# A change to a kernel

A Trainium2 kernel in raw Bass. Each change is traced through the code before it is run; then its result is given, and at the end why.

## The inputs

From the reference program:

~~~python
D_MODEL = 1024
BATCH = 1
SEQ = 512
DEPTH = 2
DEC_BATCH = 8
DEC_SEQ = 4
PAST_LEN = 2048
PAGE_SIZE = 128
HEAD_DIM = 64
NSA_W = D_MODEL // 2
GM_W = D_MODEL // 4
POOL_W = D_MODEL // 4
MIX_W = NSA_W + GM_W + POOL_W
N_HEADS = NSA_W // HEAD_DIM
N_KV_HEADS = 2
GROUP = N_HEADS // N_KV_HEADS
CMP_STRIDE = 16
CMP_LEN = 2 * CMP_STRIDE
CMP_HID = HEAD_DIM
SLC_BLOCK = 64
SLC_TOPK = 16
WINDOW = 512
WIN_QB = 128
SLC_QC = 32
FORCE_SCORE = 1.0e4
ROPE_THETA = 10000.0
SCALE = HEAD_DIM ** -0.5
GM_HEADS = GM_W // HEAD_DIM
GM_CHUNK = 128
POOL_GROUPS = 4
POOL_GW = POOL_W // POOL_GROUPS
POOL_WINDOWS = (2, 4, 8, 16)
POOL_HIST = max(POOL_WINDOWS) - 1
D_FF = 256 * ((8 * D_MODEL // 3 + 255) // 256)
ALPHA = (2 * DEPTH) ** 0.25
BETA = (8 * DEPTH) ** -0.25
LN_EPS = 1e-5
Q_W = N_HEADS * HEAD_DIM
KV_W = 2 * N_KV_HEADS * HEAD_DIM
GATE_W = 3 * N_HEADS
N_IN = SPLITS[-1] + POOL_W
kernel_name = 'nsa_gmlp_pool_hybrid_step'
~~~

The reference program's inputs, by name, type and shape:

~~~text
x_prompt: float32 [1, 512, 1024]
x_sample: float32 [8, 4, 1024]
cache_kv_cmp: float32 [2, 160, 128, 2, 2, 64]
cache_kv_slc: float32 [2, 160, 128, 2, 2, 64]
state_kv_win: float32 [2, 8, 512, 2, 2, 64]
state_pool: float32 [2, 8, 15, 256]
page_table: int32 [8, 16]
ln_g: float32 [2, 3, 1024]
ln_b: float32 [2, 3, 1024]
ffn_w_in: float32 [2, 2, 1024, 5632]
ffn_w_out: float32 [2, 2, 2816, 1024]
w_in: float32 [2, 1024, 2072]
w_o: float32 [2, 1024, 1024]
cmp_pe: float32 [2, 2, 32, 64]
cmp_w1: float32 [2, 2, 32, 64, 64]
cmp_w2: float32 [2, 2, 64, 64]
gm_ln_g: float32 [2, 256]
gm_ln_b: float32 [2, 256]
gm_ws: float32 [2, 4, 128, 128]
gm_b: float32 [2, 4, 128]
pool_w: float32 [2, 4, 64, 64]
pool_scale: float32 [2, 256]
~~~

## The kernel

This version passes the check below. Parts that the changes do not touch are left out, as marked.

~~~python
import numpy as np
import concourse.bass as bass
from concourse import mybir
from contextlib import ExitStack
F32 = mybir.dt.float32
FR = mybir.dt.float32r
BF16 = mybir.dt.bfloat16
I32 = mybir.dt.int32
ACT = mybir.ActivationFunctionType
ALU = mybir.AluOpType
X = mybir.AxisListType.X
ds = bass.ds
P = 128
DEPTH, D, DFF = 2, 1024, 2816
TP, B, TS = 512, 8, 4
NS = B * TS
T = TP + NS
TH = T // 2
KD, KF = D // P, DFF // P
PAST, PAGE, NPG = 2048, 128, 16
HD, SCALE = 64, 64 ** -0.5
ALPHA = (2 * DEPTH) ** 0.25
EPS, NEG = 1e-5, -1e30
CW, NCH = 352, 6
# ... lines 25 to 42 left out
NPHYS = B * NPG * 5 // 4
LOT = 8
# ... lines 45 to 49 left out
NWI, NWO, NCR = 50, 22, 18
# ... lines 51 to 57 stand in the diff
               ("wadd", TS), ("nadd", 2 * NS), ("headm", 24), ("selmap", 32), ("band", 4 * 143), ("band0", 4 * 16),
# ... lines 59 to 69 left out
def at(l, per_layer, n):
    return l * per_layer + n
def step(l, steps, name):
    return at(l, len(steps), steps.index(name) + 1)
def build(nc, x_in, wi, wo, cmp_t, slc_k, slc_v, win_k, win_v, win_rows, hist_rows, table, par, consts, tri,
          o_x, o_cmp_p, o_cmp_s, o_slc_p, o_slc_s, o_win_p, o_win_s, o_pool_p, o_pool_s, o_gv):
    ctx = ExitStack()
    sb = lambda n, s, d=F32: ctx.enter_context(nc.sbuf_tensor(n, s, d))
    sem = lambda n: ctx.enter_context(nc.semaphore(n))
    with ctx:
        x = sb("x", [P, KD, T])
        N_R, N_Q, N_K, N_C = KD * T, 4 * TP, 2 * TP, 2 * 4096
# ... lines 82 to 84 left out
        M = sb("M", [P, AT_KC + max(N_KC + N_VC, 4 * T)])
        R = M[:, 0:N_R]
        at_wi = -(-nc.sbuf_base // 32) * 32
        WI = sb("WI", [P, 2, 16, P])
        at_wo = -(-nc.sbuf_base // 32) * 32
        WO = sb("WO", [P, 2, KF * P])
# ... lines 91 to 94 left out
        CR = M[:, N_R + N_Q + N_K:N_R + N_Q + N_K + N_C].rearrange("p (a n) -> p a n", a=2)
        XS = N_R + N_Q + N_K + N_C - 2 * KD * T
# ... lines 97 to 99 left out
        wi_hi = over("wi_hi", [P, 2, 16, P], FR, offset=at_m)
        wo_hi = [over("wo_hi%d" % p, [P, KF * P], FR, offset=at_m + 4 * (XS - (p + 1) * KF * P)) for p in range(2)]
# ... lines 102 to 105 left out
        wi_lo = over("wi_lo", [P, 2, 16, P], FR, offset=at_wi)
        wm_hi = over("wm_hi", [P, 2, 16, P], FR, offset=at_wo)
        wi_first = over("wi_first", [P, 16, P], FR, offset=at_m + 4 * (XS - KF * P))
        wo_lo = over("wo_lo", [P, 2, KF * P], FR, offset=at_wo)
        xs_flat = over("xs", [P, 2 * KD * T + P - NS], FR, offset=at_m + 4 * XS)
        xs = xs_flat[:, 0:2 * KD * T].rearrange("p (a k t) -> p a k t", a=2, k=KD)
        Qblk = sb("Qblk", [P, B, 2, TS, 4])
        hidb = sb("hidb", [HD, 4, 2, P])
        Z = sb("Z", [P, 3264])
# ... lines 115 to 119 left out
        pt_sb = sb("pt_sb", [1, B * NPG], I32)
        PS = ctx.enter_context(nc.psum_tensor("PS", [P, 8, 512], F32))
# ... lines 122 to 129 left out
        sq = Z[:, 0:T]
        mu, rs = Z[:, 2 * T:3 * T], Z[:, 3 * T:4 * T]
        ysum, qsum = Z[:, 4 * T:5 * T], Z[:, 5 * T:6 * T]
# ... lines 133 to 173 left out
        lnp = prm("ln").rearrange("p (s a k) -> p s a k", s=3, a=2)
        w1 = WI[:, 0, :, :]
# ... lines 176 to 178 left out
        x_loaded, x_late, par_loaded, tab_loaded = sem("x_loaded"), sem("x_late"), sem("par_loaded"), sem("tab_loaded")
        con_loaded = sem("con_loaded")
# ... lines 181 to 186 stand in the diff
        sums_ready, stats_ready, var_ready, std_ready = (sem("sums_ready"), sem("stats_ready"), sem("var_ready"),
                                                         sem("std_ready"))
        xn_ready, x_ready = sem("xn_ready"), sem("x_ready")
        pj_ready, pj_freed, acts_done = sem("pj_ready"), sem("pj_freed"), sem("acts_done")
        rope_ready, gvar_ready, gstd_ready, gv_ready = (sem("rope_ready"), sem("gvar_ready"), sem("gstd_ready"),
                                                        sem("gv_ready"))
# ... lines 193 to 204 left out
        ct_ready, ct_done = sem("ct_ready"), sem("ct_done")
        stored, out_stored = sem("stored"), sem("out_stored")
        set_up = sem("set_up")
        wi_rounded, wi_split = sem("wi_rounded"), sem("wi_split")
        wo_rounded, wo_split = sem("wo_rounded"), sem("wo_split")
        wm_rounded, wm_split = sem("wm_rounded"), sem("wm_split")
# ... lines 211 to 217 stand in the diff
        block = ctx.enter_context(nc.Block())
        @block.sync
        def _(sp):
            def load_wi(l, s, p):
                sp.wait_ge(wi_done, at(l, NWI, s + 1))
# ... lines 223 to 228 left out
            def ffn_in(l, bi, first):
                with sp.Fori(first, KF // 2) as i:
                    for p in range(2):
                        load_wi(l, bi + 2 * i + p, p)
# ... lines 233 to 236 left out
            def load_pages(l, first, n, src, p, width):
                with sp.Fori(0, n // LOT) as g:
                    pages = nc.values_load_multi_w_load_instructions(
                        pt_sb[0:1, ds(first + LOT * g, LOT)], engines=[mybir.EngineType.SP],
                        min_val=0, max_val=NPHYS - 1)[1]
                    for j, page in enumerate(pages):
                        sp.dma_start(CR[:, p, ds((LOT * g + j) * width, width)],
# ... lines 244 to 250 stand in the diff
                    for n, page in enumerate(pages):
                        sp.dma_start(CR[:, h, ds((LOT * j + n) * P, P)],
                                     src[ds(l * NPHYS + page, 1), :, :].rearrange("o p n -> p (o n)")
                                     ).then_inc(cr_full[h], 16)
            sp.dma_start(x[:, :, 0:TH], x_in[:, :, 0:TH]).then_inc(x_loaded, 16)
# ... lines 256 to 263 left out
            with sp.Fori(0, DEPTH) as l:
# ... lines 265 to 283 left out
                def load_groups(first, src):
                    with sp.Fori(0, 2) as a:
                        for h in range(2):
                            sp.wait_ge(cr_freed, at(l, NCR, first + 1 + 2 * a + h))
                            own(sp)
                            load_half(l, a, h, src)
# ... lines 290 to 298 left out
                ffn_in(l, KF + 6, 0)
                ffn_out(l, KD + NCH)
# ... lines 301 to 307 stand in the diff
            sp.wait_ge(wi_full[1], 16 * at(DEPTH, NWI // 2, 1))
        @block.gpsimd
        def _(pool):
# ... lines 311 to 313 left out
            pool.drain()
            nc.gpsimd.tensor_tensor(xs_flat[:, 2 * KD * T:2 * KD * T + P - NS], pad, pad, ALU.subtract)
            pool.drain().then_inc(set_up, 1)
            def low_wo(n, p):
# ... lines 318 to 335 stand in the diff
                               pj[0:NS, NT, C_P:C_P + 256]).then_inc(stored, 16)
# ... lines 337 to 347 left out
                        pool.dma_start(ows[:, 508:512, :], pj[0:NS, NT, c0:c0 + 256]).then_inc(stored, 16)
# ... lines 349 to 354 stand in the diff
                                            wm_hi[:, n % 2, :, :].bitcast(F32), ALU.subtract).then_inc(wm_split, 1)
                with pool.Fori(0, KD // 2) as i:
                    for p in range(2):
                        low_wo(at(l, NCH + KD, NCH + p + 1) + 2 * i, p)
            pool.wait_ge(stored, 16 * 11 * DEPTH)
        @block.tensor
        def _(pe):
            def mm(out, lhsT, rhs, start, stop):
                return nc.tensor.matmul(out, lhsT, rhs, start=start, stop=stop, skip_group_check=True)
            def three(out, ws, xk, first, last):
# ... lines 365 to 382 stand in the diff
                    own(pe)
                    for k in range(KD):
                        for side in range(2):
                            for a in range(2):
                                last = three(PS[:, 4 * p + 2 * side + a, 0:TH],
                                             [w[:, p, 8 * side + k, :] for w in (wi_hi, wi_lo)],
# ... lines 389 to 407 stand in the diff
            def ffn_out_3(l, bo):
                y0 = Y_AT[2]
                def products(p, k, a):
                    n = (k >= KH[0]) + (k >= KH[1])
                    hi = h_hi[n][:, k - (0, KH[0], KH[1])[n], :]
                    return three(PS[:, 2 * p + a, 0:TH],
                                 [w[:, k * P:(k + 1) * P] for w in (wo_hi[p], wo_lo[:, p, :])],
                                 [hi[:, a * TH:(a + 1) * TH], h_lo[:, k, a * TH:(a + 1) * TH]],
                                 k == 0, k == KF - 1)
                def begin(i, p):
                    pe.wait_ge(wo_split, at(l, NCH + KD, NCH + p + 1) + 2 * i)
                    pe.wait_ge(y_added, at(l, NY, y0 + p + 1) + 2 * i)
                    own(pe)
                def item(i, p, first=False):
                    begin(i, p)
                    for k in range(KF):
                        if first and k % 2 == 0:
# ... lines 425 to 427 left out
                    last.then_inc(wo_done, 1)
                def last_pair():
                    for a in range(2):
                        for p in range(2):
                            if a == 0:
# ... lines 433 to 439 stand in the diff
                item(0, 0, True)
                item(0, 1)
                with pe.Fori(1, KD // 2 - 1) as i:
# ... lines 443 to 445 left out
            def ffn_out(l, f, bo, beside):
# ... lines 447 to 467 left out
                def last_item(i, p):
                    begin(i, p)
                    beside(i, p, 0)
# ... lines 471 to 477 stand in the diff
                            beside(i, p, 1)
                    pe.drain().then_inc(wo_done, 1)
# ... lines 480 to 486 left out
            def ln_stats(l, s, a):
                pe.wait_ge(sums_ready, at(l, 6, 2 * s + a + 1))
                for i, src in enumerate((ysum, qsum)):
                    mm(PS[:, 4 + 2 * i + a, 0:TH], ones, src[:, a * TH:(a + 1) * TH], True, True).then_inc(stats_ready, 1)
            def project(l):
                def product(p, t, k):
                    return three(PS[:, t, 0:CW],
                                 [xs_flat[:, o:o + P] for o in (k * T + t * P, (KD + k) * T + t * P)],
                                 [w[:, k * CW:(k + 1) * CW] for w in (wo_hi[p], wo_lo[:, p, :])],
                                 k == 0, k == KD - 1)
                def chunk(i, p):
                    pe.wait_ge(wo_split, at(l, NCH + KD, p + 1) + 2 * i)
                    for t in range(5):
                        pe.wait_ge(pj_freed, at(l, 30, 5 * p + t + 1) + 10 * i)
                        for k in range(KD):
                            last = product(p, t, k)
                        last.then_inc(pj_ready, 1)
                    pe.drain().then_inc(wo_done, 1)
                pe.wait_ge(wo_split, at(l, NCH + KD, 1))
                pe.wait_ge(pj_freed, at(l, 30, 5))
                own(pe)
                for a, tiles in ((0, (0, 1)), (1, (2, 3, 4))):
                    for k in range(KD):
                        pe.wait_ge(x_split, at(l, NX, 2 * KD + KD * a + k + 1))
                        for t in tiles:
# ... lines 512 to 518 stand in the diff
                with pe.Fori(1, NCH // 2) as i:
                    for p in range(2):
                        chunk(i, p)
            def rows_to_cols(l):
# ... lines 523 to 525 left out
                for u in range(10):
# ... lines 527 to 530 left out
                    if u < 8:
                        for t in range(NT):
                            if u < 4:
                                src = pj[:, t, u * P:(u + 1) * P]
# ... lines 535 to 583 left out
            def compress_beside(l):
                def beside(i, p, after):
                    base = at(l, 18, 0) + 4 * i
                    if not after:
                        pe.wait_ge(cr_full[p], 16 * (at(l, CR_DMAS, NPG) + NPG * i))
                    for v in (2 * p, 2 * p + 1):
                        if after:
                            compressed(base, v, NC_S)
                        else:
                            pe.wait_ge(cm_freed, base + v + 1)
                            hidden(v)
                    if not after:
                        pe.drain().then_inc(cr_freed, 1)
                return beside
# ... lines 598 to 640 left out
            def win_scores(l):
# ... lines 642 to 648 stand in the diff
                           knew[:, kind, :], True, True)
                for b in range(B):
# ... lines 651 to 664 left out
            def win_values(l):
# ... lines 666 to 672 stand in the diff
                        for j in range(4):
# ... lines 674 to 677 left out
                pe.drain().then_inc(cr_freed, 1)
            def slc_scores(l, n):
                a, h = n // 2, n % 2
# ... lines 681 to 687 stand in the diff
                        k0 = (LOT * j + 4 * q) * P
                        last = mm(PS[32 * j:32 * j + 32, 6 + q, :], Qblk[:, 4 * a + j, :, :, :], CR[:, h, k0:k0 + 512],
                                  True, True)
                    last.then_inc(sk_ready, 1)
                pe.drain().then_inc(cr_freed, 1)
# ... lines 693 to 707 left out
            def slc_values(l, n):
                a, h = n // 2, n % 2
# ... lines 710 to 716 stand in the diff
                    for j in range(4):
                        last = mm(PS[32 * j:32 * j + 32, 5, a * P:(a + 1) * P], WI[:, a, LOT * h + c, 32 * j:32 * j + 32],
                                  CR[:, h, (LOT * j + c) * P:(LOT * j + c + 1) * P], False, h == 1 and c == LOT - 1)
# ... lines 720 to 851 left out
            def mixer_out(l):
# ... lines 853 to 871 left out
                for a in range(2):
                    for q in range(2):
                        if a == 0:
# ... lines 875 to 890 stand in the diff
                compress_pe(l)
                ffn_out(l, 0, 0, compress_beside(l))
# ... lines 893 to 914 left out
# ... lines 915 to 923 stand in the diff
                return nc.scalar.activation(out, in_, func, **kw)
            def round_wi(l, bi, p, i):
                act.wait_ge(wi_full[p], 16 * (at(l, NWI // 2, bi // 2 + 1) + i))
                af(wi_hi[:, p, :, :], WI[:, p, :, :], ACT.Copy).then_inc(wi_rounded, 1)
            def round_wo(l, bo, p, i):
                act.wait_ge(wo_full[p], 16 * (at(l, NWO // 2, bo // 2 + 1) + i))
                af(wo_hi[p][:, :], WO[:, p, :], ACT.Copy).then_inc(wo_rounded, 1)
            def round_first(l, bi):
                act.wait_ge(wi_full[0], 16 * at(l, NWI // 2, bi // 2 + 1))
                af(wi_first[:, :, :], WI[:, 0, :, :], ACT.Copy).then_inc(wi_rounded, 1)
            def ffn_in(l, f, bi):
                def silu(i, p):
                    act.wait_ge(wi_done, at(l, NWI, (KF + 6) * f + p + 3) + 2 * i)
                    act.wait_ge(gu_freed, at(l, 44, 22 * f + p + 1) + 2 * i)
                    af(sil[:, p, :, :], PS[:, 4 * p:4 * p + 2, 0:TH], ACT.Silu).then_inc(sil_ready, 1)
                with act.Fori(0, KF // 2 - 1) as i:
                    for p in range(2):
                        silu(i, p)
                        round_wi(l, bi, p, i + 1)
                silu(KF // 2 - 1, 0)
                if f == 1:
                    round_wo(l, KD + NCH, 0, 0)
                silu(KF // 2 - 1, 1)
# ... lines 947 to 970 left out
            def square_half(l, s, n, k, a):
                act.wait_ge(y_added, at(l, NY, Y_AT[s] + n + 3))
                af(sq[:, a * TH:(a + 1) * TH], x[:, k, a * TH:(a + 1) * TH], ACT.Square).then_inc(sq_ready, 1)
# ... lines 974 to 979 left out
            def squares(l, beside):
# ... lines 981 to 988 left out
                beside(KD // 2 - 1, 1)
            def deviation(l, s, a):
                act.wait_ge(var_ready, at(l, 6, 2 * s + a + 1))
# ... lines 992 to 1006 stand in the diff
                        r = ROWS[t]
                        act.wait_ge(pj_ready, at(l, 30, 5 * p + t + 1) + 10 * i)
                        af(pj[0:r, t, ds(2 * CW * i + CW * p, CW)], PS[0:r, t, 0:CW], ACT.Copy)\
# ... lines 1010 to 1031 left out
            def compress_beside(l):
                def beside(i, p):
                    for v in (2 * p, 2 * p + 1):
                        gelu(at(l, 18, 0) + 4 * i, v, NC_S)
                return beside
# ... lines 1037 to 1095 left out
            def pooling(l):
# ... lines 1097 to 1104 left out
                act.drain()
            act.sem_inc(hid_ready, 1)
            act.sem_inc(x_ready, 1)
            act.sem_inc(sk_freed, 2)
            for a in range(2):
# ... lines 1110 to 1116 stand in the diff
            with act.Fori(0, DEPTH) as l:
# ... lines 1118 to 1131 stand in the diff
                af(grs, gmv[:, :, 1], ACT.Sqrt, bias=cst("eps")).then_inc(gstd_ready, 1)
# ... lines 1133 to 1144 left out
                    AT["slc_turn_1"] + 3: lambda: slc_columns(l, 6), AT["slc_turn_1"] + 4: lambda: slc_columns(l, 7)}
# ... lines 1146 to 1176 stand in the diff
            def settle():
                dve.drain()
            def tt(out, a, b, op):
                return V.tensor_tensor(out, a, b, op)
            def low_first(n):
                dve.wait_ge(wi_rounded, n)
                tt(wi_lo[:, 0, :, :], WI[:, 0, :, :], wi_first[:, :, :].bitcast(F32), ALU.subtract)\
                    .then_inc(first_split, 1)
            def low_wi(l, f, n, p):
                dve.wait_ge(wi_rounded, at(l, 2 * KF, KF * f + 1) + n)
                tt(wi_lo[:, p, :, :], WI[:, p, :, :], wi_hi[:, p, :, :].bitcast(F32), ALU.subtract)\
                    .then_inc(wi_split, 1)
            def ffn_in(l, f):
                def product(i, p):
                    dve.wait_ge(sil_ready, at(l, 44, 22 * f + p + 1) + 2 * i)
                    V.scalar_tensor_tensor(h[:, ds(2 * i + p, 1), :].rearrange("p o (a t) -> p (o a) t", a=2),
                                           sil[:, p, :, :], 0.5, PS[:, 4 * p + 2:4 * p + 4, 0:TH],
                                           ALU.mult, ALU.mult).then_inc(gu_freed, 1)
                with dve.Fori(0, KF // 2 - 1) as i:
                    for p in range(2):
                        product(i, p)
                        low_wi(l, f, 2 * i + p + 2, p)
                for p in range(2):
                    product(KF // 2 - 1, p)
# ... lines 1201 to 1210 left out
            def add_y(l, s, beside=None):
# ... lines 1212 to 1217 stand in the diff
                    if s == 1:
                        dve.wait_ge(y_ready, at(l, KD - 2, p + 1) + 2 * i)
                    else:
                        dve.wait_ge(wo_done, at(l, NWO, (KD + NCH) * (s // 2) + p + 3) + 2 * i)
                    xk = x[:, ds(2 * i + p, 1), :].rearrange("p o t -> p (o t)")
# ... lines 1223 to 1234 left out
                        whole(i, p)
# ... lines 1236 to 1258 stand in the diff
                dve.wait_ge(stats_ready, at(l, 12, 4 * s + 2 * a + 1))
                V.tensor_scalar(m, PS[:, 4 + a, 0:TH], 1.0 / D, None, ALU.mult)
                settle()
                tt(r, m, m, ALU.mult)
# ... lines 1263 to 1276 stand in the diff
                V.reciprocal(r, r)
# ... lines 1278 to 1305 stand in the diff
                    r = ROWS[t]
# ... lines 1307 to 1403 left out
            def compress_beside(l):
                def beside(i, p, after):
                    for v in (2 * p, 2 * p + 1):
                        if after:
                            compressed(at(l, 18, 0) + 4 * i, v, NC_S, 2 * i + p)
                        else:
                            hidden_sum(at(l, 18, 0) + 4 * i, v, P, True)
                return beside
# ... lines 1412 to 1619 left out
            def turn_rows(l):
                dve.drain().then_inc(ct_done, 1)
                for k in range(2):
# ... lines 1623 to 1625 left out
                    dve.drain().then_inc(ct_done, 1)
            for s, n in ((gu_freed, 2), (y_added, 2), (pj_freed, 5), (tr_freed, 2), (cm_freed, 2), (kc_ready, 2)):
                dve.sem_inc(s, n)
            dve.wait_ge(set_up, 1)
            own(dve)
# ... lines 1631 to 1637 stand in the diff
            low_wi(0, 0, 1, 1)
            with dve.Fori(0, DEPTH) as l:
                ffn_in(l, 0)
# ... lines 1641 to 1648 stand in the diff
                compress_prompt(l)
# ... lines 1650 to 1662 left out
                for k in range(KD):
# ... lines 1664 to 1677 stand in the diff
    return r // 32, r // 16 % 2, r // 4 % 4, r % 4
# ... lines 1679 to 1808 left out
~~~

## The check

Each version is built for the chip and then run in the instruction-level simulator with its race detector on. The run must end, and the outputs must be finite and agree with the reference within bounds. A version can fail by a data race, a semaphore race, a deadlock, NaN or inf, wrong values, a read of memory that it has not written, or a refusal by the build. The simulator fills memory that was never written with NaN and refuses most reads of bytes that still belong to an earlier tile. The race detector takes semaphore waits and drains, with what follows from them, as order. Queue order serves between TensorE's matmuls and transposes, except in the row-tile case below; on another engine it does not order a compute instruction's write after an earlier compute instruction's read, whatever the distance. It also counts as data races, when nothing orders them, two engines on one PSUM bank and 32-partition quadrant, reads included; two matmuls from different row tiles of one tiling mode into one bank and quadrant; and two Pool instructions in which different Q7 cores both read or both write the same 16 partitions, the cores being counted from each operand's start partition. A wait on an engine's compute instruction covers its earlier compute instructions. Most reads of SBUF or PSUM bytes last written under another tensor's name are refused, padding included.

## Change 1, to the kernel above

~~~diff
--- before.py
+++ after.py
@@ -51,7 +51,7 @@
 NY, Y_AT = 29, (0, 9, 19)
 NHF, HF_AT = 10, (0, 2, 6)
 NX = 3 * 2 * KD
-CR_DMAS = 4 * NPG + 1 + 2 * 2 * NPG + 2 * 2 * NPG
+CR_DMAS = 4 * NPG + 1 + 2 * NPG + 2 * NPG
 CONST = {}
 _at = 0
 for _n, _w in (("cos", 5 * 32), ("sin", 5 * 32), ("ident", P), ("ones", P), ("cadd", 4 * 31),
@@ -181,6 +181,7 @@
         wi_full = [sem("wi_full0"), sem("wi_full1")]
         wo_full = [sem("wo_full0"), sem("wo_full1")]
         cr_full = [sem("cr_full0"), sem("cr_full1")]
+        cr_late = [sem("cr_late0"), sem("cr_late1")]
         wi_done, wo_done, cr_freed = sem("wi_done"), sem("wo_done"), sem("cr_freed")
         sil_ready, gu_freed = sem("sil_ready"), sem("gu_freed")
         y_ready, y_added, sq_ready = sem("y_ready"), sem("y_added"), sem("sq_ready")
@@ -211,7 +212,7 @@
         cat_rounded, cat_split = sem("cat_rounded"), sem("cat_split")
         h_rounded, h_split = sem("h_rounded"), sem("h_split")
         x_split, first_split = sem("x_split"), sem("first_split")
-        half_ready = sem("half_ready")
+        half_ready, hi_ready = sem("half_ready"), sem("hi_ready")
         waited = sem("waited")
         def own(eng):
             eng.sem_inc(waited, 1)
@@ -244,7 +245,7 @@
                                      src[ds(l * NPHYS + page, 1), :, :].rearrange("o p n -> p (o n)")
                                      ).then_inc(cr_full[p], 16)
             def load_half(l, a, h, src):
-                with sp.Fori(0, 4) as j:
+                with sp.Fori(0, 2) as j:
                     pages = nc.values_load_multi_w_load_instructions(
                         pt_sb[0:1, ds(4 * NPG * a + NPG * j + LOT * h, LOT)], engines=[mybir.EngineType.SP],
                         min_val=0, max_val=NPHYS - 1)[1]
@@ -301,7 +302,7 @@
                 for p in range(2):
                     load_wi(l, NWI + p, p)
             for a in range(2):
-                sp.wait_ge(x_ready, NX * DEPTH + KD * (a + 1) + 1)
+                sp.wait_ge(x_ready, NX * DEPTH - 2 * KD + KD * (a + 1) + 1)
                 own(sp)
                 sp.dma_start(o_x[:, :, a * TH:(a + 1) * TH], x[:, :, a * TH:(a + 1) * TH]).then_inc(out_stored, 16)
             sp.wait_ge(out_stored, 32)
@@ -318,18 +319,34 @@
                 pool.wait_ge(wo_rounded, n)
                 nc.gpsimd.tensor_tensor(wo_lo[:, p, :], WO[:, p, :], wo_hi[p][:, :].bitcast(F32),
                                         ALU.subtract).then_inc(wo_split, 1)
+            def load_groups(l, first, src, a):
+                for h in range(2):
+                    pool.wait_ge(cr_freed, at(l, NCR, first + 1 + 2 * a + h))
+                    own(pool)
+                    with pool.Fori(2, 4) as j:
+                        pages = nc.values_load_multi_w_load_instructions(
+                            pt_sb[0:1, ds(4 * NPG * a + NPG * j + LOT * h, LOT)], engines=[mybir.EngineType.Pool],
+                            min_val=0, max_val=NPHYS - 1)[1]
+                        for n, page in enumerate(pages):
+                            pool.dma_start(CR[:, h, ds((LOT * j + n) * P, P)],
+                                           src[ds(l * NPHYS + page, 1), :, :].rearrange("o p n -> p (o n)")
+                                           ).then_inc(cr_late[h], 16)
+            pool.wait_ge(tab_loaded, 16)
+            own(pool)
             with pool.Fori(0, DEPTH) as l:
-                pool.wait_ge(x_ready, at(l, NX, 2 * KD + 1))
+                pool.wait_ge(x_ready, at(l, NX, 1))
                 own(pool)
                 pool.dma_start(PR[:, :], par[ds(l, 1), :, :].rearrange("o p n -> p (o n)")).then_inc(par_loaded, 16)
-                low_wo(at(l, NCH + KD, 2), 1)
                 with pool.Fori(0, NCH // 2 - 1) as i:
                     for p in range(2):
                         low_wo(at(l, NCH + KD, p + 3) + 2 * i, p)
                 pool.wait_ge(pj_freed, at(l, 30, 30 + 5))
                 own(pool)
+                pool.wait_ge(wo_done, at(l, NWO, KD + NCH + 2))
+                own(pool)
                 lw = lambda t, n: t[ds(l, 1)].rearrange(n)
                 pool.dma_start(lw(o_pool_p, "o s n -> (o s) n"), pj[P - 15:P, NT - 1, C_P:C_P + 256]).then_inc(stored, 16)
+                load_groups(l, B, slc_k, 0)
                 ops = lw(o_pool_s, "o b s n -> (o b) s n")
                 pool.dma_start(ops[:, 0:11, :], lw(hist_rows, "o b s n -> (o b) s n")[:, 4:15, :]).then_inc(stored, 16)
                 pool.dma_start(lw(o_pool_s, "o b s n -> (o b) s n")[:, 11:15, :],
@@ -349,6 +366,9 @@
                 pool.wait_ge(gv_ready, at(l, 1, 1))
                 own(pool)
                 pool.dma_start(lw(o_gv, "o s n -> (o s) n"), pj[0:NS, NT, C_V:C_V + 256]).then_inc(stored, 16)
+                load_groups(l, B, slc_k, 1)
+                for a in range(2):
+                    load_groups(l, B + 6, slc_v, a)
                 for n in range(4):
                     pool.wait_ge(wm_rounded, at(l, 4, n + 1))
                     nc.gpsimd.tensor_tensor(wi_lo[:, n % 2, :, :], WI[:, n % 2, :, :],
@@ -365,18 +385,24 @@
                 for n, (i, j) in enumerate(((0, 0), (0, 1), (1, 0))):
                     r = mm(out, ws[i], xk[j], first and n == 0, last and n == 2)
                 return r
-            def ffn_in(l, f, bi, x_at, between=None):
-                def half(p, a, ws, first=False):
-                    for k in range(KD):
-                        if first:
-                            pe.wait_ge(x_split, at(l, NX, x_at + KD * a + k + 1))
-                        for side in range(2):
-                            last = three(PS[:, 4 * p + 2 * side + a, 0:TH], [w[:, 8 * side + k, :] for w in ws],
-                                         [xs[:, part, k, a * TH:(a + 1) * TH] for part in range(2)],
-                                         k == 0, k == KD - 1)
-                        if first and a == 0 and k == KD // 2 and between:
-                            between()
-                    return last
+            def half(l, p, a, ws, x_at=None, between=None):
+                for k in range(KD):
+                    if x_at is not None:
+                        pe.wait_ge(x_split, at(l, NX, x_at + KD * a + k + 1))
+                    for side in range(2):
+                        last = three(PS[:, 4 * p + 2 * side + a, 0:TH], [w[:, 8 * side + k, :] for w in ws],
+                                     [xs[:, part, k, a * TH:(a + 1) * TH] for part in range(2)],
+                                     k == 0, k == KD - 1)
+                    if between and k == 1:
+                        between()
+                return last
+            w_first = [wi_first, wi_lo[:, 0, :, :]]
+            def first_half(l, f, x_at, between=None):
+                pe.wait_ge(first_split, at(l, 2, f + 1))
+                pe.wait_ge(gu_freed, at(l, 44, 22 * f + 1))
+                own(pe)
+                half(l, 0, 0, w_first, x_at, between)
+            def ffn_in(l, f, x_at):
                 def item(n, p):
                     pe.wait_ge(wi_split, at(l, 2 * (KF - 1), (KF - 1) * f) + n)
                     pe.wait_ge(gu_freed, at(l, 44, 22 * f + 1) + n)
@@ -389,19 +415,13 @@
                                              [xs[:, part, k, a * TH:(a + 1) * TH] for part in range(2)],
                                              k == 0, k == KD - 1)
                     last.then_inc(wi_done, 1)
-                def first_pair():
-                    w0, w1 = [wi_first, wi_lo[:, 0, :, :]], [w[:, 1, :, :] for w in (wi_hi, wi_lo)]
-                    pe.wait_ge(first_split, at(l, 2, f + 1))
-                    pe.wait_ge(gu_freed, at(l, 44, 22 * f + 1))
-                    own(pe)
-                    half(0, 0, w0, True)
-                    pe.wait_ge(wi_split, at(l, 2 * (KF - 1), (KF - 1) * f + 1))
-                    pe.wait_ge(gu_freed, at(l, 44, 22 * f + 2))
-                    own(pe)
-                    half(1, 0, w1)
-                    half(0, 1, w0, True).then_inc(wi_done, 1)
-                    half(1, 1, w1).then_inc(wi_done, 1)
-                first_pair()
+                w1 = [w[:, 1, :, :] for w in (wi_hi, wi_lo)]
+                pe.wait_ge(wi_split, at(l, 2 * (KF - 1), (KF - 1) * f + 1))
+                pe.wait_ge(gu_freed, at(l, 44, 22 * f + 2))
+                own(pe)
+                half(l, 1, 0, w1)
+                half(l, 0, 1, w_first, x_at).then_inc(wi_done, 1)
+                half(l, 1, 1, w1).then_inc(wi_done, 1)
                 with pe.Fori(0, (KF - 2) // 4) as i:
                     for q in range(4):
                         item(4 * i + q + 2, q % 2)
@@ -433,7 +453,7 @@
                                 begin(KD // 2 - 1, p)
                             for k in range(KF):
                                 last = products(p, k, a)
-                                if (a, p, k) == (1, 0, KF // 2):
+                                if (a, p, k) == (1, 0, 4):
                                     ln_stats(l, 2, 0)
                             last.then_inc(half_ready, 1)
                     pe.drain().then_inc(wo_done, 2)
@@ -471,7 +491,7 @@
                     for a in range(2):
                         for k in range(KF):
                             last = product(p, k, a)
-                            if (a, k) == (1, KF // 2):
+                            if (a, k) == (1, 2):
                                 ln_stats(l, 0, 0)
                         last.then_inc(half_ready, 1)
                         if a == 0:
@@ -512,7 +532,7 @@
                             last = product(0, t, k)
                             if k == KD - 1:
                                 last.then_inc(pj_ready, 1)
-                        if a == 0 and k == KD // 2:
+                        if a == 0 and k == 1:
                             ln_stats(l, 0, 1)
                 pe.drain().then_inc(wo_done, 1)
                 chunk(0, 1)
@@ -642,7 +662,7 @@
                 pe.wait_ge(sk_freed, at(l, 8, 8 + 2))
                 pe.wait_ge(sm_dve, step(l, DVE_STEPS, "masked"))
                 own(pe)
-                pe.wait_ge(cr_full[0], 16 * at(l, CR_DMAS, 8 * NPG + 1))
+                pe.wait_ge(cr_full[0], 16 * at(l, CR_DMAS, 6 * NPG + 1))
                 for a in range(2):
                     for kind in range(2):
                         mm(PS[:, 5, 64 * kind + 32 * a:64 * kind + 32 * a + 32], Qblk[:, 4 * a:4 * a + 4, :, :, :],
@@ -666,7 +686,7 @@
                 c0 = C_KV + 512 + P
                 pe.wait_ge(sm_act, step(l, ACT_STEPS, "win_columns"))
                 own(pe)
-                pe.wait_ge(cr_full[1], 16 * at(l, CR_DMAS, 8 * NPG + 1))
+                pe.wait_ge(cr_full[1], 16 * at(l, CR_DMAS, 6 * NPG + 1))
                 for a in range(2):
                     mm(PS[:, 5, a * P:(a + 1) * P], new_pT[:, 0, a, :], pj[0:NS, NT, c0:c0 + P], True, False)
                     for c in range(NW):
@@ -681,7 +701,8 @@
                 if n == 0:
                     pe.wait_ge(sm_toact, step(l, TO_ACT_STEPS, "cp_scores"))
                     own(pe)
-                pe.wait_ge(cr_full[h], 16 * at(l, CR_DMAS, 4 * NPG + 2 * NPG * (a + 1)))
+                pe.wait_ge(cr_full[h], 16 * at(l, CR_DMAS, 4 * NPG + NPG * (a + 1)))
+                pe.wait_ge(cr_late[h], 16 * at(l, 4 * NPG, NPG * (a + 1)))
                 for q in range(2):
                     pe.wait_ge(sk_freed, at(l, 8, 2 * n + q + 1))
                     for j in range(4):
@@ -710,7 +731,8 @@
                 c0 = C_KV + 256 + P
                 pe.wait_ge(sm_act, step(l, ACT_STEPS, "slc_columns_7" if a else "new_columns"))
                 own(pe)
-                pe.wait_ge(cr_full[h], 16 * at(l, CR_DMAS, 8 * NPG + 1 + 2 * NPG * (a + 1)))
+                pe.wait_ge(cr_full[h], 16 * at(l, CR_DMAS, 6 * NPG + 1 + NPG * (a + 1)))
+                pe.wait_ge(cr_late[h], 16 * at(l, 4 * NPG, 2 * NPG + NPG * (a + 1)))
                 if h == 0:
                     mm(PS[:, 5, a * P:(a + 1) * P], new_pT[:, 1, a, :], pj[0:NS, NT, c0:c0 + P], True, False)
                 for c in range(LOT):
@@ -875,16 +897,17 @@
                             begin(n, q)
                         for k in range(KD):
                             last = products(n, q, k, a)
+                            if (a, q, k) == (1, 0, 3):
+                                ln_stats(l, 1, 0)
                         last.then_inc(half_ready, 1)
-                        if (a, q) == (1, 0):
-                            ln_stats(l, 1, 0)
                 pe.drain().then_inc(wi_done, 1)
             pe.sem_inc(wi_done, 2)
             pe.sem_inc(w2_ready, 2)
             pe.sem_inc(wo_done, 2)
             pe.sem_inc(cr_freed, 2)
+            first_half(0, 0, 0)
             with pe.Fori(0, DEPTH) as l:
-                ffn_in(l, 0, 0, 0)
+                ffn_in(l, 0, 0)
                 pe.wait_ge(con_loaded, 32)
                 pe.wait_ge(set_up, 1)
                 own(pe)
@@ -915,9 +938,10 @@
                 pooling(l)
                 turn_rows(l)
                 mixer_out(l)
-                ffn_in(l, 1, KF + 6, 4 * KD, lambda: ln_stats(l, 1, 1))
+                first_half(l, 1, 4 * KD, lambda: ln_stats(l, 1, 1))
+                ffn_in(l, 1, 4 * KD)
                 ffn_out_3(l, KD + NCH)
-                ln_stats(l, 2, 1)
+                first_half(l, 2, 6 * KD, lambda: ln_stats(l, 2, 1))
         @block.scalar
         def _(act):
             def af(out, in_, func, **kw):
@@ -992,15 +1016,53 @@
                 r = rs[:, a * TH:(a + 1) * TH]
                 af(r, r, ACT.Sqrt, bias=cst("eps")).then_inc(std_ready, 1)
                 act.wait_ge(par_loaded, 16 * at(l, 1, 1))
-            def normalised(l, s, a):
+            def rounded(l, s, a, k):
+                act.wait_ge(xn_ready, at(l, NX, 2 * KD * s + KD * a + k + 1))
+                sl = slice(a * TH, (a + 1) * TH)
+                af(xs[:, 0, k, sl], x[:, k, sl], ACT.Identity, bias=lnp[:, s, 1, k:k + 1]).then_inc(hi_ready, 1)
+            def shifted(l, s, a, k):
+                act.wait_ge(x_split, at(l, NX, 2 * KD * (s + 1) + KD * a + k + 1))
+                xk = x[:, k, a * TH:(a + 1) * TH]
+                af(xk, xk, ACT.Identity, bias=lnp[:, s, 1, k:k + 1]).then_inc(x_ready, 1)
+            def ln(l, s):
+                chunks = (KD - 1,) if s == 0 else (KD - 2, KD - 1)
+                def squares_of(a, n):
+                    square_half(l, s, KD - len(chunks) + a * len(chunks) + n, chunks[n], a)
+                if s == 0:
+                    round_wo(l, KD, 0, 0)
+                for n in range(len(chunks)):
+                    squares_of(0, n)
+                if s == 1:
+                    round_first(l, KF + 6)
+                deviation(l, s, 0)
                 for k in range(KD):
-                    act.wait_ge(xn_ready, at(l, NX, 2 * KD * s + KD * a + k + 1))
-                    xk = x[:, k, a * TH:(a + 1) * TH]
-                    af(xs[:, 0, k, a * TH:(a + 1) * TH], xk, ACT.Identity, bias=lnp[:, s, 1, k:k + 1],
-                       scale=lnp[:, s, 0, k:k + 1])
-                    act.drain()
-                    af(xk, xk, ACT.Identity, bias=lnp[:, s, 1, k:k + 1],
-                       scale=lnp[:, s, 0, k:k + 1]).then_inc(x_ready, 1)
+                    rounded(l, s, 0, k)
+                    if k == 1 and s == 2:
+                        act.wait_ge(half_ready, at(l, NHF, HF_AT[2] + 3))
+                        own(act)
+                        round_first(l, NWI)
+                    if k in (1, 3) and s == 1:
+                        squares_of(1, k // 2)
+                    if k == 3 and s == 0 or k == 5 and s == 2:
+                        squares_of(1, 0)
+                    if k == 6 and s == 1:
+                        round_wi(l, KF + 6, 1, 0)
+                    if k >= 3:
+                        shifted(l, s, 0, k - 3)
+                if s == 2:
+                    squares_of(1, 1)
+                    round_wi(l, NWI, 1, 0)
+                for k in range(KD - 3, KD):
+                    shifted(l, s, 0, k)
+                deviation(l, s, 1)
+                for k in range(KD):
+                    rounded(l, s, 1, k)
+                    if k == 1 and s == 0:
+                        round_wo(l, KD, 1, 0)
+                    if k >= 5:
+                        shifted(l, s, 1, k - 5)
+                for k in range(3, KD):
+                    shifted(l, s, 1, k)
             def project(l):
                 def take(i, p):
                     for t in range(5):
@@ -1110,7 +1172,7 @@
                 act.wait_ge((x_loaded, x_late)[a], 16)
                 for k in range(KD):
                     sl = slice(a * TH, (a + 1) * TH)
-                    af(xs[:, 0, k, sl], x[:, k, sl], ACT.Copy).then_inc(x_ready, 1)
+                    af(xs[:, 0, k, sl], x[:, k, sl], ACT.Copy).then_inc(hi_ready, 1)
                 if a == 0:
                     round_first(0, 0)
             round_wi(0, 0, 1, 0)
@@ -1118,14 +1180,7 @@
                 ffn_in(l, 0, 0)
                 compress_pe(l)
                 squares(l, compress_beside(l))
-                square_half(l, 0, 7, KD - 1, 0)
-                round_wo(l, KD, 0, 0)
-                deviation(l, 0, 0)
-                normalised(l, 0, 0)
-                square_half(l, 0, 8, KD - 1, 1)
-                deviation(l, 0, 1)
-                normalised(l, 0, 1)
-                round_wo(l, KD, 1, 0)
+                ln(l, 0)
                 project(l)
                 act.wait_ge(gvar_ready, at(l, 1, 1))
                 act.wait_ge(con_loaded, 32)
@@ -1146,31 +1201,11 @@
                 prompt_attention(l, pieces)
                 pooling(l)
                 mixer_out(l)
-                for q in range(2):
-                    square_half(l, 1, 6 + q, KD - 2 + q, 0)
-                round_first(l, KF + 6)
-                deviation(l, 1, 0)
-                normalised(l, 1, 0)
-                for q in range(2):
-                    square_half(l, 1, 8 + q, KD - 2 + q, 1)
-                round_wi(l, KF + 6, 1, 0)
-                deviation(l, 1, 1)
-                normalised(l, 1, 1)
+                ln(l, 1)
                 ffn_in(l, 1, KF + 6)
                 round_h(l)
                 squares_3(l)
-                for q in range(2):
-                    square_half(l, 2, 6 + q, KD - 2 + q, 0)
-                deviation(l, 2, 0)
-                act.wait_ge(half_ready, at(l, NHF, HF_AT[2] + 3))
-                own(act)
-                round_first(l, NWI)
-                normalised(l, 2, 0)
-                for q in range(2):
-                    square_half(l, 2, 8 + q, KD - 2 + q, 1)
-                round_wi(l, NWI, 1, 0)
-                deviation(l, 2, 1)
-                normalised(l, 2, 1)
+                ln(l, 2)
         @block.vector
         def _(dve):
             V = nc.vector
@@ -1212,6 +1247,8 @@
                 V.memset(ysum, 0.0)
                 V.memset(qsum, 0.0)
                 settle()
+                dve.wait_ge(x_ready, at(l, NX, 2 * KD * s + 1))
+                own(dve)
                 def whole(i, p):
                     if beside:
                         beside(i, p, 0)
@@ -1236,23 +1273,22 @@
                 if s == 0:
                     whole(KD // 2 - 1, 0)
                     beside(KD // 2 - 1, 1, 0)
-            def add_half(l, s, a, beside=None):
+            def add_half(l, s, a, n, after=None):
                 sl = slice(a * TH, (a + 1) * TH)
                 chunks = (KD - 1,) if s == 0 else (KD - 2, KD - 1)
-                for n, k in enumerate(chunks):
-                    n += a * len(chunks)
-                    dve.wait_ge(half_ready, at(l, NHF, HF_AT[s] + n + 1))
-                    V.scalar_tensor_tensor(x[:, k, sl], x[:, k, sl], ALPHA, PS[:, 2 * (k % 2) + a, 0:TH],
-                                           ALU.mult, ALU.add)
-                    dve.drain().then_inc(y_added, 1)
-                    tt(ysum[:, sl], ysum[:, sl], x[:, k, sl], ALU.add)
-                    dve.wait_ge(sq_ready, at(l, NY, Y_AT[s] + KD - len(chunks) + n + 1))
-                    tt(qsum[:, sl], qsum[:, sl], sq[:, sl], ALU.add)
+                k, m = chunks[n], a * len(chunks) + n
+                dve.wait_ge(half_ready, at(l, NHF, HF_AT[s] + m + 1))
+                V.scalar_tensor_tensor(x[:, k, sl], x[:, k, sl], ALPHA, PS[:, 2 * (k % 2) + a, 0:TH], ALU.mult, ALU.add)
+                dve.drain().then_inc(y_added, 1)
+                tt(ysum[:, sl], ysum[:, sl], x[:, k, sl], ALU.add)
+                if after:
+                    after()
+                dve.wait_ge(sq_ready, at(l, NY, Y_AT[s] + KD - len(chunks) + m + 1))
+                tt(qsum[:, sl], qsum[:, sl], sq[:, sl], ALU.add)
+                if n == len(chunks) - 1:
+                    dve.drain().then_inc(sums_ready, 1)
+                else:
                     settle()
-                if beside:
-                    beside(KD // 2 - 1, 1, 1)
-                    settle()
-                dve.sem_inc(sums_ready, 1)
             def variance(l, s, a):
                 sl = slice(a * TH, (a + 1) * TH)
                 m, r = mu[:, sl], rs[:, sl]
@@ -1263,14 +1299,15 @@
                 settle()
                 dve.wait_ge(stats_ready, at(l, 12, 4 * s + 2 * a + 2))
                 V.scalar_tensor_tensor(r, PS[:, 6 + a, 0:TH], 1.0 / D, r, ALU.mult, ALU.subtract).then_inc(var_ready, 1)
-            def normalise(l, s, a):
+            def normalise(l, s, a, beside):
                 sl = slice(a * TH, (a + 1) * TH)
                 m, r = mu[:, sl], rs[:, sl]
                 def centre(k):
                     tt(x[:, k, sl], x[:, k, sl], m, ALU.subtract)
                 def low(k):
-                    dve.wait_ge(x_ready, at(l, NX, 2 * KD * (s + 1) + KD * a + k + 2))
-                    tt(xs[:, 1, k, sl], x[:, k, sl], xs[:, 0, k, sl].bitcast(F32), ALU.subtract).then_inc(x_split, 1)
+                    dve.wait_ge(hi_ready, at(l, NX, 2 * KD * (s + 1) + KD * a + k + 1))
+                    V.scalar_tensor_tensor(xs[:, 1, k, sl], x[:, k, sl], lnp[:, s, 1, k:k + 1],
+                                           xs[:, 0, k, sl].bitcast(F32), ALU.add, ALU.subtract).then_inc(x_split, 1)
                 for k in range(4):
                     centre(k)
                 dve.wait_ge(std_ready, at(l, 6, 2 * s + a + 1))
@@ -1278,28 +1315,47 @@
                 settle()
                 for k in range(KD + 2):
                     if k < KD:
-                        tt(x[:, k, sl], x[:, k, sl], r, ALU.mult).then_inc(xn_ready, 1)
+                        V.scalar_tensor_tensor(x[:, k, sl], x[:, k, sl], lnp[:, s, 0, k:k + 1], r,
+                                               ALU.mult, ALU.mult).then_inc(xn_ready, 1)
                     if 3 <= k < KD - 1:
                         centre(k + 1)
                     if k >= 2:
                         low(k - 2)
                     if 3 <= k < KD - 1:
                         settle()
-            def ln(l, s):
-                if s == 1:
-                    low_first(at(l, 2 * KF, KF + 1))
+                    if k in beside:
+                        beside[k]()
+            def ln(l, s, after=None):
+                dve.wait_ge(par_loaded, 16 * at(l, 1, 1))
                 if s == 0:
                     dve.wait_ge(wo_rounded, at(l, NCH + KD, 1))
                     tt(wo_lo[:, 0, :], WO[:, 0, :], wo_hi[0][:, :].bitcast(F32), ALU.subtract).then_inc(wo_split, 1)
-                variance(l, s, 0)
-                normalise(l, s, 0)
+                    add_half(l, 0, 0, 0, after)
+                    variance(l, 0, 0)
+                    normalise(l, 0, 0, {3: lambda: add_half(l, 0, 1, 0)})
+                    variance(l, 0, 1)
+                    normalise(l, 0, 1, {})
+                    dve.wait_ge(wo_rounded, at(l, NCH + KD, 2))
+                    tt(wo_lo[:, 1, :], WO[:, 1, :], wo_hi[1][:, :].bitcast(F32), ALU.subtract).then_inc(wo_split, 1)
+                if s == 1:
+                    add_half(l, 1, 0, 0)
+                    add_half(l, 1, 0, 1)
+                    low_first(at(l, 2 * KF, KF + 1))
+                    variance(l, 1, 0)
+                    normalise(l, 1, 0, {1: lambda: add_half(l, 1, 1, 0), 3: lambda: add_half(l, 1, 1, 1)})
+                    low_wi(l, 1, 1, 1)
+                    variance(l, 1, 1)
+                    normalise(l, 1, 1, {})
                 if s == 2:
+                    add_half(l, 2, 0, 0)
+                    add_half(l, 2, 0, 1)
+                    variance(l, 2, 0)
+                    normalise(l, 2, 0, {5: lambda: add_half(l, 2, 1, 0)})
                     low_first(at(l, 2 * KF, 2 * KF + 1))
-                add_half(l, s, 1)
-                variance(l, s, 1)
-                if s:
-                    low_wi(l, s, 1, 1)
-                normalise(l, s, 1)
+                    add_half(l, 2, 1, 1)
+                    variance(l, 2, 1)
+                    low_wi(l, 2, 1, 1)
+                    normalise(l, 2, 1, {})
             def rope(l):
                 dve.wait_ge(pj_freed, at(l, 30, 5 * -(-C_GT // CW) + 5))
                 for t in range(5):
@@ -1631,7 +1687,7 @@
             for a in range(2):
                 for k in range(KD):
                     sl = slice(a * TH, (a + 1) * TH)
-                    dve.wait_ge(x_ready, 2 + KD * a + k)
+                    dve.wait_ge(hi_ready, 1 + KD * a + k)
                     tt(xs[:, 1, k, sl], x[:, k, sl], xs[:, 0, k, sl].bitcast(F32), ALU.subtract).then_inc(x_split, 1)
                 if a == 0:
                     low_first(1)
@@ -1641,8 +1697,7 @@
                 dve.wait_ge(con_loaded, 32)
                 own(dve)
                 add_y(l, 0, compress_beside(l))
-                add_half(l, 0, 0, compress_beside(l))
-                ln(l, 0)
+                ln(l, 0, lambda: compress_beside(l)(KD // 2 - 1, 1, 1))
                 rope(l)
                 rows_to_cols(l)
                 gv_norm(l)
@@ -1664,14 +1719,12 @@
                     dve.wait_ge(cat_rounded, at(l, KD, k + 1))
                     tt(xs[:, 1, k, :], cat[:, k, :], xs[:, 0, k, :].bitcast(F32), ALU.subtract).then_inc(cat_split, 1)
                 add_y(l, 1)
-                add_half(l, 1, 0)
                 ln(l, 1)
                 dve.wait_ge(stored, 16 * at(l, 11, 11))
                 own(dve)
                 ffn_in(l, 1)
                 low_h(l)
                 add_y(l, 2)
-                add_half(l, 2, 0)
                 ln(l, 2)
 def row_parts():
     r = np.arange(P)
~~~

### Trace

1. Hunks in order.
- `CR_DMAS` drops to 64+1+32+32. New semaphores are `cr_late[0..1]` and `hi_ready`.
- SP `load_half` does j = 0, 1. Pool `load_groups` does j = 2, 3 into `CR`.
- The `o_x` wait on `x_ready` falls by 16.
- Pool waits for `tab_loaded`, waits `x_ready` 48l+1 before `PR`, loses `low_wo(..2, 1)`, and waits `wo_done`.
- PE: `half` and `first_half` are split out, with one call before the loop and one after `ffn_out_3`. The `ln_stats` calls move earlier.
- PE page waits use the new counts plus `cr_late`.
- Act: `rounded`, `shifted` and `ln` replace `normalised`.
- DVE: `add_y` waits on `x_ready`, `add_half` handles one chunk, `normalise` multiplies by the scale, and `ln` interleaves and takes the `wo_lo[:, 1]` subtraction.

2. Page counts. SP gives each slot 64 compression pages. The keys are two groups of 2×8, so 32. Then come one window transfer and 32 value pages: 129 in all, equal to `CR_DMAS`. `slc_scores` waits 64+16(a+1), the window waits 97, and values wait 97+16(a+1). `cr_late` gets 32 key pages and 32 value pages, which is 4·NPG; its waits are 16, 32, 48, 64. The counts close.

3. Does Pool overwrite live bytes in `CR`? `CR` overlays nearly all of `xs`. Pool first waits `wo_done` at 22l+16. With two initial increments that means all 8+6 items, so `project` has finished reading `xs`. For keys a=0, `cr_freed` 9 and 10 mean seven and eight compressions are done. For a=1 the waits 11 and 12 follow scores n=0 and n=1. For values, 15 and 16 follow the two window uses. Pool reads `pt_sb` only after `tab_loaded`. Each reuse has its wait.

4. `x_ready`, `hi_ready`, `x_split`. `x_ready` begins at 1 and gains 48 a layer, from `shifted` only. `add_y` for s=0, 1, 2 waits 1, 17, 33 plus 48l, after the preceding shifts. The `o_x` waits are 89 and 97, and 1+48+32+8 = 89. `hi_ready` has 16 initial increments, so s=0, a=0, k=0 waits 17 and is met by its own rounding. `x_split` keeps the same 16+48l numbering, and the final `6*KD` equals 48. Reloading `PR` at layer 1 needs 49, after every `shifted`; each of those followed its `low`.

5. Can the interleaving deadlock? For s=1, DVE enters `add_half(1,1,0)` after k=1. Act needs only xn 0 and 1 before `squares_of(1,0)`. At k=3, xn 3 has been issued before the second chunk. Act's `shifted(0)` needs `low(0)`, issued at k=2. For s=2, DVE stops at k=5, and Act reaches its square after `rounded(5)`; `shifted(0)` and `shifted(1)` need lows issued at k=2 and 3. The PE stop inside `first_half` at k=1 needs lows 0 and 1, which precede the sums it awaits. No cycle appears.

6. Banks and overlays. `first_half` writes banks 0 and 2. DVE read those in `add_half(..., a=0)`, ahead of `low_first` and its `first_split`. Late DVE reads are in banks 1, 3, 5, 7. `wi_first` shares bytes with `wo_hi[0]`; Act waits for `half_ready` HF_AT[2]+3 before writing it, when p=0 is finished. `rounded(2,0,0..1)` now precedes that wait, but it writes from `XS` upward while `wo_hi[0]` ends at `XS`. The a=1 reads of `h` still overlapped `xs` writes in time in the passing version too, and the `h` addresses are left out.

7. DVE ordering within `normalise`. `centre(4)` at k=3 is followed by `settle()` before the k=4 product. `low` reads x after `hi_ready`, whose Act instruction had waited for `xn_ready`. In-place `shifted` waits for `x_split`. The new operands are SBUF tensors with a `[P,1]` scalar, a legal DVE form, and `par_loaded` precedes the scalar's first read.

8. Who increments `wo_split`? In layer 0, DVE makes increment 1 (`wo_lo[:, 0]`) at the head of `ln`. Previously Pool made increment 2 by `low_wo(at(l, NCH + KD, 2), 1)` and then 3, 4, …, in its own order. Now DVE makes the slot-1 increment after `normalise(l, 0, 1, {})`, while Pool starts directly with `low_wo(at(l, NCH + KD, p + 3) + 2 * i, p)`.

Is Pool's first increment ordered after DVE's second? Pool waits only for `wo_rounded` 3. That rounding of slot 0 waits for its third-chunk weights, hence for chunk 0's `wo_done`. Chunk 0 waits `wo_split` 1 and all `x_split`; it never waits `wo_split` 2. DVE's slot-1 subtraction comes after its last `x_split` increment, so chunk 0 does not imply it. Act's shifts wait only for `x_split` as well.

9. The waiter is `chunk(0, 1)`: `pe.wait_ge(wo_split, at(l, NCH + KD, p + 1) + 2 * i)` with p=1, i=0, value 2. It can be met by DVE 1 + DVE 2, or by DVE 1 + Pool's slot-0 subtraction for chunk 2. In the second case slot 1's low part may be unwritten or stale. Could Act's third rounding instead follow `take(0, 1)`, which needs `pj_ready` from chunk 1? That would close it. The lines of `project` after `take` are left out. The printed Act `ffn_in` rounds right after each `silu(i, p)`, and the Pool loop takes slots singly, so per-slot rounding is the natural reading, but it is not shown. Buffer safety itself supplies no extra edge: slot 0's reuse depends on chunk 0 alone.

10. Other sums: `wi_split`, `first_split`, `sums_ready` and `y_added` stay with DVE only. `stored` stays at 11 a layer, with the page loads counted elsewhere.

11. Weighing: the pages, xs overlay, PSUM halves and interleave close by the waits named. The one printed ordering that was lost is between two engines' increments of `wo_split`, ahead of a wait on the exact value 2. A slow DVE lets Pool's increment satisfy it, and no printed line orders them. The forecast is a semaphore race at the first projection, with a pass if the left-out Act order delays the third rounding.

Verdict before the run: it fails with a semaphore race (chance of passing: 27 in 100).

### Result

The version failed with a semaphore race.

~~~text
SemaphoreRace: Pool (I-1812) increments semaphore 174:wo_split from 2 to 3 and is not ordered after PE (I-5249)'s wait for it >= 2, which can be met by DVE (I-11574) (incremented it to 2) and also by this update: on hardware the wait may pass after either.
~~~

## Trying a fix

Steps 8 and 9 found it: Pool's increment from 2 to 3 is the first `low_wo` of its loop, PE's wait for 2 is `chunk(0, 1)`, and DVE's increment to 2 is the `wo_lo[:, 1, :]` subtraction. Pool must start after that increment.

~~~diff
--- before.py
+++ after.py
@@ -338,4 +338,6 @@
                 own(pool)
                 pool.dma_start(PR[:, :], par[ds(l, 1), :, :].rearrange("o p n -> p (o n)")).then_inc(par_loaded, 16)
+                pool.wait_ge(wo_split, at(l, NCH + KD, 2))
+                own(pool)
                 with pool.Fori(0, NCH // 2 - 1) as i:
                     for p in range(2):
~~~

Pool's increments now follow both DVE increments that PE's wait counts, 14l+1 and 14l+2, so none can stand in for the second. DVE needs no Pool work of this layer for either, and PE's first chunk needs only the first, so no cycle arises. Counts and space stay the same apart from `waited`. The remaining risk is a second fault behind this one, in the interleaving, the page loads or the overlays whose lines are left out. Chance of passing: 66 in 100.

The patched version passed the check.

The run confirms that the reported race on the wait is gone with the added order; `own(pool)` was not tested alone, and the patched version was not run on a chip. The patch cures the fault. It gives up the overlap of Pool's first subtraction with DVE's slot-1 one. "DVE needs no Pool work of this layer" is false: `ln` waits for `par_loaded`, from Pool's `PR` load, which stands before the new wait. "Pool must start after that increment" is too strict: only Pool's increment has to be ordered, and an order after PE's wait would serve as well.

## Why change 1 failed

The rule behind the message: an increment that a wait does not count, and that could meet it in place of a counted one, must be ordered after the wait, or after the increments that the wait counted. In the passing kernel Pool ran `low_wo(at(l, NCH + KD, 2), 1)` before its loop, so one engine made that update and the next in program order, and the wait always meant slot 1.

A chip could be harmed: if DVE lags, PE multiplies by `wo_lo[:, 1, :]` before it is written. The code permits that order, though it needs the load of chunk 2's weights, Act's rounding and Pool's subtraction to beat one DVE subtraction (not run).

The trace in hindsight. Steps 8 and 9 decided it and hold. Step 1 is wrong on one call: `ln_stats(l, 2, 1)` does not move earlier but later, from right after `ffn_out_3` to after `k == 1` inside `first_half`. Step 6's list of late DVE reads leaves out banks 4 and 6, which `variance(l, 1, 0)` reads after `low_first`; `first_half` writes neither bank. Recounted: 64+1+32+32 = 129 transfers; 22l+16 stands for 14 items plus 2 initial increments; 1+48+32+8 = 89. Step 9 left open whether Act's third rounding follows `take(0, 1)`; the failing result settles that no such order protects the wait. Step 8's link from that rounding to chunk 0's `wo_done` rests on left-out load lines, and step 6 left the `h` addresses open; the patched version passed with both unchanged.

To carry over. When a change moves one of a semaphore's increments to another engine, list for each waited value which engines' increments can reach it, and find the edge that keeps the next engine's increment behind the intended one or behind the wait.
